# A change to a kernel

A Trainium2 kernel in raw Bass. Each change is traced through the code before it is run; then its result is given, and at the end why.

## The inputs

From the reference program:

~~~python
D_MODEL = 1024
BATCH = 1
SEQ = 256
DEPTH = 2
N_MEM = 256
N_A_LAYERS = DEPTH // 2
N_B_LAYERS = DEPTH - N_A_LAYERS
QBLOCK = 128
TOK_HEADS = 12
HEAD_DIM = 64
MEM_HEADS = 4
MEM_HEAD_DIM = 64
TOK_WIDTH = TOK_HEADS * HEAD_DIM
MEM_WIDTH = MEM_HEADS * MEM_HEAD_DIM
MIX_WIDTH = TOK_WIDTH + MEM_WIDTH
MLA_Q_RANK = 256
MLA_KV_RANK = 128
MLA_NOPE = 64
MLA_ROPE = 32
MLA_V = HEAD_DIM
ROPE_THETA = 10000.0
MLA_IN = MLA_Q_RANK + MLA_KV_RANK + MLA_ROPE + MEM_WIDTH
NSA_GROUPS = 2
NSA_HPG = TOK_HEADS // NSA_GROUPS
NSA_BRANCHES = 3
CMP_LEN = 32
CMP_STRIDE = 16
CMP_HIDDEN = 256
SEL_LEN = 64
SEL_TOPK = 16
WINDOW = 512
NSA_IN = TOK_WIDTH + TOK_HEADS * NSA_BRANCHES + MEM_WIDTH
NSA_KV = NSA_BRANCHES * 2 * NSA_GROUPS * HEAD_DIM
D_FF = 2816
DN_ALPHA = (2 * DEPTH) ** 0.25
DN_BETA = (8 * DEPTH) ** -0.25
LN_EPS = 1e-5
RMS_EPS = 1e-6
NEG = -1e30
FORCE_BONUS = 1e4
N_MIXERS = 2
N_A_LAYERS_2 = (DEPTH + N_MIXERS - 1) // N_MIXERS
N_B_LAYERS_2 = DEPTH // N_MIXERS
def setup_inputs(seed=0):
    out = dict(first_inputs(seed))
    for name, value in second_inputs(seed + 1).items():
        if name != "x":
            out[name + "_2"] = value
    return out
def setup_inputs(seed=0):
    import zlib
    import numpy as np
    out = dict(_drawn_inputs(seed))
    spreads = {}
    factors = {'mla_q_norm_g': 8.0,
     'mla_kv_norm_g': 8.0,
     'cmp_pos': 3.388,
     'cmp_b1': 8.0,
     'norm_g_2': 3.07,
     'hg_norm_g_2': 8.0,
     'lru_b_a_2': 50.492,
     'lru_b_x_2': 36.223,
     'final_g_2': 8.694,
     'lru_conv_b_2': 3.328}
    for name, (base, spread) in spreads.items():
        noise = np.random.default_rng([zlib.crc32(name.encode()), seed]).standard_normal(out[name].shape)
        drawn = base * np.exp(spread * noise) if base else spread * noise
        out[name] = __import__('jax').numpy.asarray(drawn.astype(out[name].dtype))
    for name, factor in factors.items():
        out[name] = (out[name] * factor).astype(out[name].dtype)
    return out
~~~

## The kernel

This version passes the check below. Parts that the changes do not touch are left out, as marked.

~~~python
import math
from contextlib import ExitStack
import numpy as np
import concourse.bass as bass
from concourse import mybir
F32 = mybir.dt.float32
U32 = mybir.dt.uint32
BF16 = mybir.dt.bfloat16
R32 = mybir.dt.float32r
ALU = mybir.AluOpType
ACT = mybir.ActivationFunctionType
AXIS = mybir.AxisListType
P = 128
T = 256
DM = 1024
KC = DM // P
TT = T // P
DEPTH = 2
D_FF = 2816
FT = D_FF // P
HEADS, HD = 12, 64
# ... lines 22 to 24 left out
CMP_LEN, CMP_STRIDE, CMP_HIDDEN = 32, 16, 256
N_CMP = (T - CMP_LEN) // CMP_STRIDE + 1
# ... lines 27 to 30 left out
PEER_HEADS, NKEYS, TOPK = 8, 128, 16
# ... lines 32 to 36 left out
PIECE = 2048
SLOTS = 6
HALF = PIECE // 2
LINE = 32
APART = 8
TILE_SLOTS = 6
Q_TILES = 2 * PEER_HEADS
U_TILES = Q_TILES
V_TILES = Q_TILES + NKEYS
LAYER_TILES = Q_TILES + 2 * NKEYS
N_TILES = DEPTH * LAYER_TILES
AHEAD = 3
# ... lines 49 to 56 left out
def piece_base(name):
    at = 0
    for part, n in STREAM:
        if part == name:
            return at
        at += n
    raise KeyError(name)
SPLIT = (("out0", 0, 4), ("out1", 0, 4), ("hg_out", 0, 4), ("lru_out", 1, 4))
def split_count(name, i, b):
    before = 0
    for part, first, end in SPLIT:
# ... lines 68 to 71 left out
PIECES_BEFORE = [piece_base("lru_in"), N_PIECES]
def columns(parts):
    at, where = 0, {}
# ... lines 75 to 86 left out
CMP_PITCH = 16
MEM_FILL = {1: (0, 6), 2: (6, 11), 3: (11, 16), 5: (16, 20), 6: (20, 24), 7: (24, 28), 8: (28, 32)}
GATE_PIECES = [0, 1, 2, 4]
LATE_PIECES = [3, 5, 6]
# ... lines 91 to 96 stand in the diff
LAYER_NORMS = 6
def turned(i):
    return i if i < LAYER_NORMS - 1 else i - 1
# ... lines 100 to 106 left out
class Chain:
# ... lines 108 to 113 left out
    def wait(self, n=None):
        self.engine.wait_ge(self.sem, self.n if n is None else n)
def build(nc, stream, tiles_in, keys_in, ada_in, c_in, xT_in, rows_in, tables_in, final_in, params_in, consts_in, attn_in,
          masks_in, out):
    ctx = ExitStack()
    with ctx:
# ... lines 120 to 122 left out
        def S(name):
            if name not in semaphores:
                semaphores[name] = ctx.enter_context(nc.semaphore(name))
            return semaphores[name]
        ring = sb("ring", [P, SLOTS, PIECE])
        ring_at = nc.sbuf_base - 4 * SLOTS * PIECE
        ring_low = nc.alloc_sbuf_tensor_at("ring_low", [P, SLOTS, PIECE], F32,
# ... lines 130 to 134 left out
        hT = sb("hT", [P, KC, T])
        out_rows = hT[:, :, :].rearrange("p (t c) w -> p t (c w)", t=TT)
        expert_src_low = nc.alloc_sbuf_tensor_at("expert_src_low", [P, KC, T], F32,
                                                 offset=nc.sbuf_base - 4 * KC * T)
        gated = sb("gated", [P, 4, T])
        hidden = sb("hidden", [P, 4, T])
        expert_src_high = nc.alloc_sbuf_tensor_at("expert_src_high", [P, KC, T], F32,
                                                  offset=nc.sbuf_base - 4 * KC * T)
# ... lines 143 to 192 left out
        hid_high = parts.take(4, T)
# ... lines 194 to 200 left out
        tile_high = dense.take(AHEAD, HALF)
# ... lines 202 to 265 left out
        Y = [ctx.enter_context(nc.psum_tensor(f"gather{i}", [P, 512], F32)) for i in range(4)]
        B = [ctx.enter_context(nc.psum_tensor(f"turn{i}", [P, 512], F32)) for i in range(4)]
        piece_loaded = [S(f"piece_loaded{i}") for i in range(SLOTS)]
        piece_done = S("piece_done")
        tile_loaded = [S(f"tile_loaded{i}") for i in range(TILE_SLOTS)]
        tile_done = S("tile_done")
        def mm(out, lhsT, rhs, start, stop):
            return nc.tensor.matmul(out, lhsT, rhs, start=start, stop=stop, skip_group_check=True)
        def arrive(pe, q, turns=0):
            pe.wait_ge(piece_loaded[q % SLOTS], 16 * (q // SLOTS + 1) + 16 * turns)
        def slot(q, *shape):
            v = ring[:, q % SLOTS, :]
            if len(shape) == 2:
                return v[:, 0:shape[0] * shape[1]].rearrange("p (a b) -> p a b", b=shape[1])
            return v[:, 0:math.prod(shape)].rearrange("p (a b c) -> p a b c", b=shape[1], c=shape[2])
        def low_mm(bank, q, b, k, start, stop):
            wl = ring_low[:, q % SLOTS, b * HALF + k * P:b * HALF + (k + 1) * P].bitcast(R32)
            return mm(bank[:, 0:T], wl, src_high[:, k, :].bitcast(R32), start, stop)
        def pair_mm(bank, i, b, k, start, stop):
            wh = w_high[:, 2 * (i % 2) + b, k * P:(k + 1) * P].bitcast(R32)
# ... lines 286 to 291 left out
        def split_home(name, i, b):
            if name in ("out0", "out1"):
                words = out_first if i == 0 else out_rest[:, i - 1, :]
            elif name == "hg_out":
                return hg_high[2 * i + b][:, :]
            else:
# ... lines 298 to 309 stand in the diff
            end = PIECES_BEFORE[l]
            return end - 1 - (end - 1 - home) % SLOTS
        def tile_words(t, memory=ring):
            return memory[:, tile_home(t), t % 2 * HALF:(t % 2 + 1) * HALF]
        def tile_mm(out, t, k, high, low, start, stop):
            cols = slice(k * P, (k + 1) * P)
            wh = tile_high[:, t % AHEAD, cols].bitcast(R32)
            wl = tile_words(t, ring_low)[:, cols].bitcast(R32)
            xh, xl = high.bitcast(R32), low.bitcast(R32)
            mm(out, wh, xh, start, False)
            mm(out, wh, xl, False, False)
            return mm(out, wl, xh, False, stop)
        def project_pair(q, bank, src, ready=None):
            w = slot(q, 2, KC, P)
            for f in range(2):
                for k in range(KC):
                    if f == 0 and ready is not None:
                        ready(k)
                    last = mm(bank[:, f * T:(f + 1) * T], w[:, f, k, :], src[:, k, :], k == 0, k == KC - 1)
            return last
# ... lines 330 to 336 stand in the diff
        def first_tile(e, k):
            if e < LAYER_NORMS:
                return S("first_s"), KC * e + k + 1
            n = 4 * (e - LAYER_NORMS) + k % 4 + 1
            return (S("first_v"), n) if k < 4 else (S("first_s"), KC * LAYER_NORMS + n)
# ... lines 342 to 350 left out
        def _(sp):
            def load(q, s):
                sp.dma_start(ring[:, s, :], stream[q]).then_inc(piece_loaded[s], 16)
            sp.dma_start(hT[:, :, :], xT_in).then_inc(S("x_loaded"), 16)
# ... lines 355 to 360 left out
            with sp.Fori(1, rounds) as i:
                for s in range(SLOTS):
                    sp.wait_ge(piece_done, i * SLOTS + (s + 1 - SLOTS))
                    load(i * SLOTS + s, s)
            for q in range(rounds * SLOTS, PIECES_BEFORE[0]):
                sp.wait_ge(piece_done, q - SLOTS + 1)
# ... lines 367 to 370 left out
            def experts(l):
                t0 = LAYER_TILES * l
                end = PIECES_BEFORE[l]
# ... lines 374 to 492 left out
        pr.at = BEFORE * T
# ... lines 494 to 508 left out
        def _(pe):
# ... lines 510 to 534 stand in the diff
                    last = nc.tensor.transpose(B[k // 4][:, k % 4 * P:(k % 4 + 1) * P],
                                               mod[:, at + k:at + k + 1].to_broadcast([P, P]), identity)
                last.then_inc(S("gates_spread"), 1)
            def ffn(m):
                q0 = piece_base(f"ffn{m}")
                t0 = FT * m
                w0 = part_base(m)
                def half(i, b, turns):
                    pe.wait_ge(S("low_ready"), w0 + 2 * i + b + 1 + 12 * turns)
                def up(i, n, turns=0):
                    for f in range(2):
                        half(i, f, turns)
                        if n >= 2:
                            pe.wait_ge(S("halves_summed"), 2 * (t0 + n - 2) + f + 1 + 8 * turns)
                        for k in range(KC):
                            last = split_mm(B[2 * (n % 2) + f], q0 + i, i, f, k)
                        last.then_inc(*((S("half_used"), 1) if f == 0 else (piece_done, 1)))
                def up_first():
                    def rest(f, k, first):
                        return low_mm(B[f], q0, f, k, first and k == 0, not first and k == KC - 1)
                    def both(f, k, first):
                        return pair_mm(B[f], 0, f, k, first and k == 0, not first and k == KC - 1)
                    if m == 0:
                        pe.wait_ge(S("source_ready"), KC)
                        for f in range(2):
                            pe.wait_ge(S("high_ready"), w0 + f + 1)
                            for k in range(KC):
                                both(f, k, True)
                        for f in range(2):
                            half(0, f, 0)
                            for k in range(KC):
# ... lines 566 to 583 stand in the diff
                    wl = ring_low[:, (q0 + i) % SLOTS, j * HALF:(j + 1) * HALF][:, cols].bitcast(R32)
                    hid = (hid_high if high else hid_low)[:, (n + j) % 4, tt * P:(tt + 1) * P].bitcast(R32)
                    out = Y[2 * tt + b][:, :]
                    last = mm(out, hid, wh, first, False)
                    return mm(out, hid, wl, False, False) if high else last
                def down(i, n, tile, turns=0, first=False):
                    for j in range(2):
# ... lines 591 to 596 left out
                        last.then_inc(*((S("half_used"), 1) if j == 0 else (piece_done, 1)))
# ... lines 598 to 643 left out
                def ready(k):
                    pe.wait_ge(S("mix_low"), PAIRS * m + k + 1)
# ... lines 646 to 668 left out
            def attend(m):
# ... lines 670 to 690 left out
                for n in range(len(us) + 4):
# ... lines 692 to 725 left out
                    if n >= 4:
# ... lines 727 to 733 left out
                        for r, half in enumerate(u["halves"]):
                            first = u["kind"] == "mla" or (r == 0 and u["tt"] != 1)
# ... lines 736 to 742 left out
            def ready_for(m, kind):
# ... lines 744 to 746 left out
                    return [("mem_ready", 2 * (m + 1))]
# ... lines 748 to 756 stand in the diff
                mm(B[3][:, T:2 * T], mean_mat, c_sq[:, 2, :], True, True).then_inc(S("latent_sums"), 1)
                mem_kv(0, 0, 4 * KC)
                q0 = piece_base("mla_up")
# ... lines 760 to 762 left out
                for i in range(6):
                    bank = B[i % 4]
# ... lines 765 to 787 left out
                for i in range(4):
# ... lines 789 to 791 left out
                              True, True)
# ... lines 793 to 801 stand in the diff
                    arrive(pe, q0 + i)
                    w = slot(q0 + i, 8, T)
# ... lines 804 to 838 left out
                                  w[:, 2, k * HD:(k + 1) * HD], k == 0, k == 1)
# ... lines 840 to 853 stand in the diff
                        for s in range(TT):
                            last = nc.tensor.transpose(Y[0][:, s * 64:s * 64 + HEADS * 3], gates_wide[:, s * P:(s + 1) * P],
# ... lines 856 to 861 stand in the diff
                    h = 2 * i + b
                    wh = hin_high[h % 4][:, k * P:(k + 1) * P].bitcast(R32)
# ... lines 864 to 870 stand in the diff
                    last.then_inc(*((S("half_used"), 1) if b == 0 else (piece_done, 1)))
# ... lines 872 to 881 stand in the diff
                    for b in range(2):
                        pe.wait_ge(S("low_ready"), part_base(4) + 2 * i + b + 1)
                        for k in range(KC):
                            last = product(i, b, k)
# ... lines 886 to 941 left out
            def out_by_source(name, src, src_low, ready, bank_free=None, native=0, tail=3):
# ... lines 943 to 948 left out
                def product(k, n):
                    out, tok, cols = Y[n][:, :], slice(n // 2 * P, (n // 2 + 1) * P), slice(n % 2 * 512, (n % 2 + 1) * 512)
                    if k < native:
                        return mm(out, src[:, k, tok], slot(q0 + k // 2, 2, DM)[:, k % 2, cols], k == 0, k == KC - 1)
                    xh, xl = expert_src_high[:, k, tok].bitcast(R32), src_low[:, k, tok].bitcast(R32)
                    wh = split_home(name, k // 2, k % 2)[:, cols].bitcast(R32)
                    wl = split_half(name, k // 2, k % 2, ring_low)[:, cols].bitcast(R32)
                    mm(out, xh, wh, k == 0, False)
                    mm(out, xh, wl, False, False)
                    return mm(out, xl, wh, False, k == KC - 1)
# ... lines 959 to 967 left out
                for n in range(4):
                    for k in range(KC - tail, KC):
# ... lines 970 to 972 left out
                        last = product(k, n)
                        if n == 3 and k % 2 == 1:
                            last.then_inc(piece_done, 1)
                    if n < 3:
# ... lines 977 to 987 stand in the diff
                    w = slot(q0 + GATE_PIECES[i], 8, 2, P)
                    for f in range(8):
                        n = 4 * i + f // 2
                        bank = B[n % 4]
# ... lines 992 to 1001 left out
                def late(j):
                    q = q0 + LATE_PIECES[j]
                    arrive(pe, q)
                    project_pair(q, Y[j], hT).then_inc(piece_done, 1)
# ... lines 1006 to 1015 left out
                keep_going(B[2], 14)
# ... lines 1017 to 1022 stand in the diff
                e0 = NKEYS * l
                g0 = N_GROUPS * l
                def scores(h):
# ... lines 1026 to 1030 left out
                    for j in range(4):
                        tt, hp = j // 2, 2 * h + j % 2
                        last = mm(Y[h % 4][:, j * P:(j + 1) * P], peer_qT[:, hp, tt * P:(tt + 1) * P],
# ... lines 1034 to 1053 stand in the diff
                    project(u0 + n, B[n % 3][:, 0:T], turns)
                def gates(j, turns=0):
# ... lines 1056 to 1062 left out
                def down_mm(n, tt, b, high, first=False):
                    t = v0 + n
                    cols = slice(b * HALF // 2, (b + 1) * HALF // 2)
                    vh = tile_high[:, t % AHEAD, cols].bitcast(R32)
                    vl = tile_words(t, ring_low)[:, cols].bitcast(R32)
                    hid = (expert_high if high else expert_low)[:, n % 4, tt * P:(tt + 1) * P].bitcast(R32)
                    out = Y[2 * tt + b][:, :]
# ... lines 1070 to 1076 stand in the diff
                    for tt in range(TT):
                        for b in range(2):
                            down_mm(n, tt, b, True, first)
                            last = down_mm(n, tt, b, False)
                    last.then_inc(tile_done, 1)
                def down_last():
# ... lines 1083 to 1093 left out
                    for b in range(2):
                        for n in range(NKEYS - 3, NKEYS):
                            last = passes(n, 1, b)
                            if b == 1:
                                last.then_inc(tile_done, 1)
# ... lines 1099 to 1141 left out
                down_last()
            pe.wait_ge(S("x_loaded"), 16)
# ... lines 1144 to 1172 stand in the diff
            def run(out, in_, func, **kw):
                return nc.scalar.activation(out, in_, func, **kw)
            def evacuate(i, tt, columns):
                for k in columns:
                    act.wait_ge(S("rows_turned"), turn_count(turned(i), tt, k))
                    run(hT[:, k, tt * P:(tt + 1) * P], turn_home(tt, k), ACT.Identity,
                        bias=offset_of(i, k), scale=gain_of(i, k)).then_inc(S(("first_s", "input_s")[tt]), 1)
# ... lines 1180 to 1236 left out
            def source_high(norm, src_high=src_high):
                def chunk(k):
                    if norm is not None:
                        e = turned(norm)
                        act.wait_ge(*first_tile(e, k))
                        act.wait_ge(S(("input_v", "input_s")[k // 4]), KC // 2 * e + k % 4 + 1)
                    run(src_high[:, k, :].bitcast(R32), hT[:, k, :], ACT.Copy).then_inc(S("source_high"), 1)
                return chunk
# ... lines 1245 to 1251 stand in the diff
                run(hin_high[h % 4][:, :].bitcast(R32), ring[:, q % SLOTS, b * HALF:(b + 1) * HALF], ACT.Copy)\
                    .then_inc(S("high_ready"), 1)
            def take_gate_rows(r):
                act.wait_ge(S("gates_spread"), r + 1)
# ... lines 1256 to 1271 stand in the diff
                    .then_inc(S("split_high"), 1)
# ... lines 1273 to 1288 stand in the diff
                        weight_high(q0 + i + 2, i, 1, turns)
                if m < ADA_STAGES:
                    act.wait_ge(S("c_loaded"), 16 * (m + 1))
                    run(c_row, c_row, ACT.Silu).then_inc(S("c_ready"), 1)
# ... lines 1293 to 1306 left out
            def mem_keys(m):
                act.wait_ge(piece_done, piece_base(f"mem{m}") + 1)
                run(k_mem[:, :, :], Y[1][:, :], ACT.Copy).then_inc(S("mem_ready"), 1)
            def mem_values(m):
                act.wait_ge(piece_done, piece_base(f"mem{m}") + 3)
                run(v_mem[:, :, :], Y[2][:, :], ACT.Copy).then_inc(S("mem_ready"), 1)
# ... lines 1313 to 1585 left out
            def peer(l):
# ... lines 1587 to 1590 left out
                def high(t, turns=0):
                    act.wait_ge(tile_loaded[tile_slot(t)], 16 * tile_turn(t) + 32 * turns)
                    run(tile_high[:, t % AHEAD, :].bitcast(R32), tile_words(t), ACT.Copy)\
                        .then_inc(S("tile_high"), 1)
                def done(t, turns=0):
                    act.wait_ge(tile_done, t + 1 + 12 * turns)
# ... lines 1597 to 1626 left out
                def down(n, turns=0):
                    if n + AHEAD >= NKEYS:
                        return
                    done(v0 + n, turns)
                    if n + AHEAD < NKEYS:
                        high(v0 + n + AHEAD, turns)
# ... lines 1633 to 1640 stand in the diff
                for h in range(8):
                    for f in range(2):
                        t = t0 + 2 * h + f
                        done(t)
# ... lines 1645 to 1654 left out
                for n in range(48, BEFORE):
# ... lines 1656 to 1659 left out
                    if n == BEFORE - 3:
                        for j in range(3):
                            act.wait_ge(S("choices_turned"), 3 * l + j + 1)
                            run(keyed[:, j, :], Y[j][:, 0:T], ACT.Copy).then_inc(S("keyed_ready"), 1)
# ... lines 1664 to 1691 left out
            attend(1)
# ... lines 1693 to 1700 stand in the diff
            rms_norm(8)
# ... lines 1702 to 1705 left out
        def _(dve):
# ... lines 1707 to 1710 left out
            def evacuate_first(i, k):
                dve.wait_ge(S("rows_turned"), turn_count(turned(i), 0, k))
                V.tensor_scalar(hT[:, k, 0:P], turn_home(0, k), gain_of(i, k), offset_of(i, k), ALU.mult, ALU.add)\
                    .then_inc(S("first_v"), 1)
            def evacuate(i, after=None):
                for k in range(4):
                    dve.wait_ge(S("rows_turned"), turn_count(turned(i), 1, k))
                    V.tensor_scalar(hT[:, k, P:T], turn_home(1, k), gain_of(i, k), offset_of(i, k), ALU.mult, ALU.add)\
                        .then_inc(S("input_v"), 1)
                    if after is not None and k >= 1:
                        after(k - 1)
                if after is not None:
                    for k in range(3, KC):
                        after(k)
            def split_low(name, i, b):
                dve.wait_ge(S("split_high"), split_count(name, i, b))
                V.tensor_tensor(split_half(name, i, b, ring_low).bitcast(R32), split_half(name, i, b, ring),
                                split_home(name, i, b), ALU.subtract).then_inc(S("split_low"), 1)
            def half(b):
                return slice(b * DM // 2, (b + 1) * DM // 2)
            def layer_stat(i, tt, b, ready):
                dve.wait_ge(*ready[2 * tt + b])
# ... lines 1733 to 1745 left out
            def layer_norm(i, ready, after=None):
                for tt in range(TT):
# ... lines 1748 to 1751 left out
                    for b in range(2):
                        V.tensor_scalar(n_rows[:, tt, half(b)], n_rows[:, tt, half(b)], moments[:, tt, 0:1],
                                        inverse[:, tt:tt + 1], ALU.subtract, ALU.mult).then_inc(S("normed"), 1)
# ... lines 1755 to 1839 left out
            def output(tt, b):
                V.scalar_tensor_tensor(out_rows[:, tt, half(b)], x_rows[:, tt, half(b)], rms_inverse[:, tt:tt + 1],
                                       final_row[:, half(b)], ALU.mult, ALU.mult).then_inc(S("output_ready"), 1)
            def source_low(stage, src_high=src_high, src_low=src_low):
                def chunk(k):
                    dve.wait_ge(S("source_high"), KC * stage + k + 1)
                    V.tensor_tensor(src_low[:, k, :].bitcast(R32), hT[:, k, :], src_high[:, k, :],
                                    ALU.subtract).then_inc(S("source_ready"), 1)
                return chunk
            def hin_rest(h):
                i, b = divmod(h, 2)
                s, cols = (piece_base("hg_in") + i) % SLOTS, slice(b * HALF, (b + 1) * HALF)
                dve.wait_ge(S("high_ready"), part_base(4) + h + 1)
                V.tensor_tensor(ring_low[:, s, cols].bitcast(R32), ring[:, s, cols], hin_high[h % 4][:, :],
                                ALU.subtract).then_inc(S("low_ready"), 1)
            def weight_low(stage, q, i, b, turns=0, loop=6):
                cols = slice(b * HALF, (b + 1) * HALF)
                dve.wait_ge(S("high_ready"), part_base(stage) + 2 * i + b + 1 + 2 * loop * turns)
                V.tensor_tensor(ring_low[:, q % SLOTS, cols].bitcast(R32), ring[:, q % SLOTS, cols],
# ... lines 1859 to 1865 stand in the diff
                V.tensor_copy(hid_high[:, n4, :].bitcast(R32), hidden[:, n4, :]).then_inc(S(high), 1)
                dve.wait_ge(S(high), n + 1)
                V.tensor_tensor(hid_low[:, n4, :].bitcast(R32), hidden[:, n4, :], hid_high[:, n4, :],
                                ALU.subtract).then_inc(S(ready), 1)
            def ffn(m):
# ... lines 1871 to 1876 left out
                def step(i, n, turns=0):
                    if m < ADA_STAGES:
                        ada_sum(i, turns)
                    if i + 2 < FFN_PIECES:
                        weight_low(m, q0 + i + 2, i + 2, 0, turns)
# ... lines 1882 to 1893 stand in the diff
                                               gated[:, n % 4, :], ALU.mult, ALU.mult)\
# ... lines 1895 to 1907 left out
            def mla():
# ... lines 1909 to 1931 left out
                for i in range(6):
                    bank = B[i % 4][:, :].rearrange("p (a t) -> p a t", t=T)
# ... lines 1934 to 2217 left out
            def lru():
# ... lines 2219 to 2280 left out
                for k in range(2, KC):
                    split_low("lru_out", k // 2, k % 2)
                    dve.wait_ge(S("out_high"), KC + k - 1)
                    V.tensor_tensor(lru_low[:, k, :].bitcast(R32), lru_out[:, k, :], expert_src_high[:, k, :],
                                    ALU.subtract).then_inc(S("out_low"), 1)
            class Lows:
# ... lines 2287 to 2293 stand in the diff
                    while self.t < t:
                        self.low(self.t)
                        self.t += 1
                def share(self, n):
                    self.owed += n
                    self.until(self.t + int(self.owed))
                    self.owed -= int(self.owed)
            def top16(rows, spare, top, index, n, lows):
# ... lines 2302 to 2310 left out
                each(lambda r: V.max_index(index(r)[:, 8:16], top(r)[:, 8:16], spare(r)))
            def peer(l):
                t0 = LAYER_TILES * l
# ... lines 2314 to 2320 stand in the diff
                lows.until(t0 + 6)
                for h in range(8):
# ... lines 2323 to 2459 left out
            nsa()
            attend(1)
# ... lines 2462 to 2469 stand in the diff
            rms_norm(8, 1, expert_ends(0))
            lru()
# ... lines 2472 to 2474 left out
        def _(pool):
# ... lines 2476 to 2481 left out
            def update_step(i, s):
                tt = s // 2
                if s == 0:
                    pool.wait_ge(S("table_loaded"), 16 * (i + 1))
                    pool.wait_ge(*((S("input_v"), 4 * (i + 1)) if i not in (1, 4) else
# ... lines 2487 to 2497 left out
            def update_rows(i):
                for s in range(4):
# ... lines 2500 to 2506 stand in the diff
                load(m, 0, 0)
                load(m, 1, 1)
                for i in range(2):
                    next_tile(m, i)
                done = 0
                if m == 1:
# ... lines 2513 to 2517 left out
                    done = 8
# ... lines 2519 to 2543 left out
    half = ROPE // 2
# ... lines 2545 to 2548 left out
        at = ATTN[name]
# ... lines 2550 to 2569 left out
    rows, cols = w.shape
# ... lines 2571 to 2590 left out
        gate, up = tiles(w_gu[:, :D_FF]), tiles(w_gu[:, D_FF:])
# ... lines 2592 to 2688 left out
~~~

## The check

Each version is built for the chip and then run in the instruction-level simulator with its race detector on. The run must end, and the outputs must be finite and agree with the reference within bounds. A version can fail by a data race, a semaphore race, a deadlock, NaN or inf, wrong values, a read of memory that it has not written, or a refusal by the build. The simulator fills memory that was never written with NaN and refuses most reads of bytes that still belong to an earlier tile. The race detector takes semaphore waits and drains, with what follows from them, as order. Queue order serves between TensorE's matmuls and transposes, except in the row-tile case below; on another engine it does not order a compute instruction's write after an earlier compute instruction's read, whatever the distance. It also counts as data races, when nothing orders them, two engines on one PSUM bank and 32-partition quadrant, reads included; two matmuls from different row tiles of one tiling mode into one bank and quadrant; and two Pool instructions in which different Q7 cores both read or both write the same 16 partitions, the cores being counted from each operand's start partition. A wait on an engine's compute instruction covers its earlier compute instructions. Most reads of SBUF or PSUM bytes last written under another tensor's name are refused, padding included.

## Change 1, to the kernel above

~~~diff
--- before.py
+++ after.py
@@ -91,6 +91,7 @@
 HG_LEVELS = [64, 32, 16, 8, 4, 2, 1, 0]
 N_MASKS = len(HG_LEVELS) * P
 FFN_PIECES = 33
+WHOLE = (1, 3, 4)
 ADA_TILES = 12 * KC
 ADA_STAGES = 3
 ADA_PER_STAGE = ADA_TILES // ADA_STAGES
@@ -298,12 +299,14 @@
                 words = lru_high[i - 1]
             return words[:, b * HALF:(b + 1) * HALF]
         def part_base(stage):
-            return 2 * FFN_PIECES * stage
+            return 2 * FFN_PIECES * stage - sum(s <= stage for s in WHOLE)
         def tile_slot(t):
             return t % LAYER_TILES % TILE_SLOTS
         def tile_turn(t):
             s = tile_slot(t)
             return t // LAYER_TILES * len(range(s, LAYER_TILES, TILE_SLOTS)) + t % LAYER_TILES // TILE_SLOTS + 1
+        def split_tile(t):
+            return t - t // LAYER_TILES
         def tile_home(t):
             return (tile_slot(t) // 2 + t // LAYER_TILES) % (TILE_SLOTS // 2)
         def last_piece(l, home):
@@ -330,7 +333,7 @@
         def turn_home(tt, k):
             bank = B[3] if tt == 1 and k < 2 else Y[2 * tt + k // 4]
             return bank[:, k % 4 * P:(k % 4 + 1) * P]
-        FILLERS = [(0, 11), (0, 8), (0, 8), (0, 8), (0, 8), (31, 3), (6, 11), (5, 11), (3, 11)]
+        FILLERS = [(0, 0), (0, 0), (0, 0), (0, 0), (0, 0), (31, 0), (6, 0), (5, 0), (3, 0)]
         TURN_ENDS = [(0, 3), (0, 7), (1, 1), (1, 3), (1, 7)]
         def turn_count(e, tt, k):
             return len(TURN_ENDS) * e + 1 + [end >= (tt, k) for end in TURN_ENDS].index(True)
@@ -510,25 +513,43 @@
             def keep_going(bank, products, left=identity, right=identity):
                 for _ in range(products):
                     mm(bank[:, 0:P], left, right, True, True)
-            def turn_rows(e):
+            def turn_rows(e, first, at=5):
                 before = FILLERS[e]
                 for tt in range(TT):
-                    if e == 2:
-                        keep_going(B[2], before[tt], hid_high[:, 0, 0:P].bitcast(R32), hid_high[:, 1, 0:P].bitcast(R32))
-                    else:
-                        keep_going(B[2], before[tt])
+                    keep_going(B[2], before[tt])
+                    if tt == 1:
+                        for k in range(at):
+                            first(0, k)
                     for k in range(KC):
                         if k % 4 == 0:
                             pe.wait_ge(S("normed"), 4 * e + 2 * tt + k // 4 + 1)
                         last = nc.tensor.transpose(turn_home(tt, k), n_rows[:, tt, k * P:(k + 1) * P], identity)
                         if (tt, k) in TURN_ENDS:
                             last.then_inc(S("rows_turned"), 1)
-            def normed(i):
+                for k in range(at, KC):
+                    first(0, k)
+                for k in range(KC):
+                    first(1, k)
+            def by_tile(i, bank, weights, done):
                 e = turned(i)
-                def ready(k):
-                    pe.wait_ge(*first_tile(e, k))
-                    pe.wait_ge(S(("input_v", "input_s")[k // 4]), KC // 2 * e + k % 4 + 1)
-                return ready
+                def first(tt, k):
+                    if tt == 0:
+                        pe.wait_ge(*first_tile(e, k))
+                    else:
+                        pe.wait_ge(S(("input_v", "input_s")[k // 4]), KC // 2 * e + k % 4 + 1)
+                    for f, words in enumerate(weights):
+                        last = mm(bank[:, f * T + tt * P:f * T + (tt + 1) * P], words(k), hT[:, k, tt * P:(tt + 1) * P],
+                                  k == 0 and f == 0 and tt == 0, k == KC - 1)
+                    if (tt, k) == (1, KC - 1) and done is not None:
+                        last.then_inc(done, 1)
+                return first
+            def pair_by_tile(i, q, bank):
+                arrive(pe, q)
+                w = slot(q, 2, KC, P)
+                return by_tile(i, bank, [lambda k, f=f: w[:, f, k, :] for f in range(2)], piece_done)
+            def half_by_tile(i, q):
+                arrive(pe, q)
+                return by_tile(i, B[0], [lambda k: ring[:, q % SLOTS, k * P:(k + 1) * P]], S("half_used"))
             def spread_gates(r):
                 at = 48 * (r // 2) + 24 * (r % 2) + 16
                 for k in range(KC):
@@ -566,18 +587,28 @@
                                 last = rest(f, k, False)
                             last.then_inc(*((S("half_used"), 1) if f == 0 else (piece_done, 1)))
                         return
-                    for f in range(2):
-                        half(0, f, 0)
+                    if m not in WHOLE:
+                        for f in range(2):
+                            half(0, f, 0)
+                        for k in range(KC):
+                            pe.wait_ge(S("source_high"), KC * m + k + 1)
+                            for f in range(2):
+                                rest(f, k, True)
+                        for k in range(KC):
+                            pe.wait_ge(S("source_ready"), KC * m + k + 1)
+                            for f in range(2):
+                                last = both(f, k, False)
+                                if k == KC - 1:
+                                    last.then_inc(*((S("half_used"), 1) if f == 0 else (piece_done, 1)))
+                        return
+                    half(0, 1, 0)
                     for k in range(KC):
                         pe.wait_ge(S("source_high"), KC * m + k + 1)
-                        for f in range(2):
-                            rest(f, k, True)
+                        rest(1, k, True)
                     for k in range(KC):
                         pe.wait_ge(S("source_ready"), KC * m + k + 1)
-                        for f in range(2):
-                            last = both(f, k, False)
-                            if k == KC - 1:
-                                last.then_inc(*((S("half_used"), 1) if f == 0 else (piece_done, 1)))
+                        last = both(1, k, False)
+                    last.then_inc(piece_done, 1)
                 def down_mm(i, n, j, tt, b, high, first=False):
                     cols = slice(b * HALF // 2, (b + 1) * HALF // 2)
                     wh = w_high[:, 2 * (i % 2) + j, cols].bitcast(R32)
@@ -748,9 +779,9 @@
                 return [("nsa_q_ready", 4), ("gates_ready", 1), ("shared_s", 4), ("shared_v", 8)]
             def mla_projections():
                 q0 = piece_base("mla_in")
-                for i in range(3):
+                for i in range(1, 3):
                     arrive(pe, q0 + i)
-                    project_pair(q0 + i, B[i], hT, normed(0) if i == 0 else None).then_inc(piece_done, 1)
+                    project_pair(q0 + i, B[i], hT).then_inc(piece_done, 1)
                 pe.wait_ge(S("latent_squares"), 1)
                 for k in range(2):
                     mm(B[3][:, 0:T], mean_mat, c_sq[:, k, :], k == 0, k == 1)
@@ -793,9 +824,8 @@
                     last.then_inc(heads_filled(n)[0], 1)
             def shared_keys():
                 q0 = piece_base("nsa_kv")
-                for i in range(2):
-                    arrive(pe, q0 + i)
-                    project_pair(q0 + i, B[i], hT, normed(2) if i == 0 else None).then_inc(piece_done, 1)
+                arrive(pe, q0 + 1)
+                project_pair(q0 + 1, B[1], hT).then_inc(piece_done, 1)
                 q0 = piece_base("cmp")
                 def hidden_rows(i):
                     j = i // 2
@@ -840,14 +870,12 @@
                 last.then_inc(piece_done, 1)
             def nsa_projections():
                 q0 = piece_base("nsa_in")
-                ready = normed(3)
                 arrive(pe, q0)
                 w = slot(q0, KC, HEADS * 3)
                 for k in range(KC):
-                    ready(k)
                     last = mm(B[2][0:HEADS * 3, 0:T], w[:, k, :], hT[:, k, :], k == 0, k == KC - 1)
-                last.then_inc(piece_done, 1)
-                for i in range(4):
+                last.then_inc(piece_done, 2)
+                for i in range(1, 4):
                     arrive(pe, q0 + 1 + i)
                     if i == 1:
                         pe.wait_ge(S("gates_copied"), 1)
@@ -856,6 +884,11 @@
                                                        identity[0:HEADS * 3, 0:HEADS * 3])
                         last.then_inc(S("gates_turned"), 1)
                     project_pair(q0 + 1 + i, B[i], hT).then_inc(piece_done, 1)
+            def nsa_first():
+                q = piece_base("nsa_in") + 1
+                arrive(pe, q)
+                w = slot(q, 2, KC, P)
+                return by_tile(3, B[0], [lambda k, f=f: w[:, f, k, :] for f in range(2)], None)
             def hgrn():
                 q0 = piece_base("hg_in")
                 def product(i, b, k):
@@ -864,7 +897,7 @@
                     wl = ring_low[:, (q0 + i) % SLOTS, b * HALF + k * P:b * HALF + (k + 1) * P].bitcast(R32)
                     xh, xl = expert_src_high[:, k, :].bitcast(R32), hin_low[:, k, :].bitcast(R32)
                     out = B[i % 4][:, b * T:(b + 1) * T]
-                    mm(out, wh, xh, k == 0 and (i > 0 or b == 0), False)
+                    mm(out, wh, xh, k == 0 and i > 0, False)
                     mm(out, wh, xl, False, False)
                     return mm(out, wl, xh, False, k == KC - 1)
                 def done(last, b):
@@ -872,10 +905,8 @@
                 pe.wait_ge(S("low_ready"), part_base(4) + 2)
                 for k in range(KC):
                     pe.wait_ge(S("source_ready"), KC * 4 + k + 1)
-                    for b in range(2):
-                        last = product(0, b, k)
-                        if k == KC - 1:
-                            done(last, b)
+                    last = product(0, 1, k)
+                done(last, 1)
                 for i in range(1, 12):
                     if i >= 4:
                         pe.wait_ge(S("hg_taken"), i - 3)
@@ -977,11 +1008,11 @@
                         last.then_inc(S("out_summed"), 1)
             def lru():
                 q0 = piece_base("lru_in")
-                for i in range(5):
+                for i in range(1, 5):
                     arrive(pe, q0 + i)
                     if i >= 4:
                         pe.wait_ge(S("lru_taken"), i - 3)
-                    project_pair(q0 + i, B[i % 4], hT, normed(8) if i == 0 else None).then_inc(piece_done, 1)
+                    project_pair(q0 + i, B[i % 4], hT).then_inc(piece_done, 1)
                 q0 = piece_base("lru_gates")
                 def gates(i):
                     arrive(pe, q0 + GATE_PIECES[i])
@@ -1017,6 +1048,10 @@
                 out_by_source("lru_out", lru_out, lru_low,
                               lambda k: pe.wait_ge(*((S("lru_mixed"), 1) if k < 2 else (S("out_low"), KC + k - 1))),
                               native=2)
+            def tile_by_tile(i, t):
+                pe.wait_ge(tile_loaded[tile_slot(t)], 16 * tile_turn(t))
+                words = tile_words(t)
+                return by_tile(i, B[0], [lambda k: words[:, k * P:(k + 1) * P]], tile_done)
             def peer(l):
                 t0 = LAYER_TILES * l
                 u0, v0 = t0 + U_TILES, t0 + V_TILES
@@ -1034,20 +1069,18 @@
                                   peer_keys[:, hp, :], True, True)
                     last.then_inc(S("peer_s_filled"), 1)
                 def project(t, out, turns=0):
-                    pe.wait_ge(S("tile_low"), t + 1 + 12 * turns)
+                    pe.wait_ge(S("tile_low"), split_tile(t) + 12 * turns)
                     for k in range(KC):
                         last = tile_mm(out, t, k, expert_src_high[:, k, :], expert_src_low[:, k, :],
                                        k == 0, k == KC - 1)
                     last.then_inc(tile_done, 1)
                 def project_first():
-                    pe.wait_ge(S("tile_low"), t0 + 2)
+                    pe.wait_ge(S("tile_low"), split_tile(t0 + 1))
                     for k in range(KC):
                         pe.wait_ge(S("source_ready"), KC * (5 + l) + k + 1)
-                        for f in range(2):
-                            last = tile_mm(B[0][:, f * T:(f + 1) * T], t0 + f, k, expert_src_high[:, k, :],
-                                           expert_src_low[:, k, :], k == 0 and f == 0, k == KC - 1)
-                            if k == KC - 1:
-                                last.then_inc(tile_done, 1)
+                        last = tile_mm(B[0][:, T:2 * T], t0 + 1, k, expert_src_high[:, k, :], expert_src_low[:, k, :],
+                                       False, k == KC - 1)
+                    last.then_inc(tile_done, 1)
                 def up(n, turns=0):
                     if n >= 3:
                         pe.wait_ge(S("expert_gelu"), e0 + n - 2 + 12 * turns)
@@ -1070,7 +1103,7 @@
                     last = mm(out, hid, vh, first, False)
                     return mm(out, hid, vl, False, False) if high else last
                 def down_ready(n, turns=0):
-                    pe.wait_ge(S("tile_low"), v0 + n + 1 + 12 * turns)
+                    pe.wait_ge(S("tile_low"), split_tile(v0 + n) + 12 * turns)
                     pe.wait_ge(S("expert_hidden"), e0 + n + 1 + 12 * turns)
                 def down(n, turns=0, first=False):
                     down_ready(n, turns)
@@ -1144,29 +1177,29 @@
             keep_going(Y[3], 7, hT[:, 0, 0:P], hT[:, 0, 0:P])
             ffn(0)
             pe.wait_ge(S("loaded"), 16 * 4)
-            turn_rows(turned(0))
+            turn_rows(turned(0), pair_by_tile(0, piece_base("mla_in"), B[0]))
             mla_projections()
             attend(0)
             mixer_out(0)
-            turn_rows(turned(1))
+            turn_rows(turned(1), half_by_tile(1, piece_base("ffn1")))
             ffn(1)
-            turn_rows(turned(2))
+            turn_rows(turned(2), pair_by_tile(2, piece_base("nsa_kv"), B[0]))
             shared_keys()
             ffn(2)
-            turn_rows(turned(3))
+            turn_rows(turned(3), nsa_first())
             nsa_projections()
             pe.wait_ge(S("nsa_q_ready"), 4)
             attend(1)
             mixer_out(1)
-            turn_rows(turned(4))
+            turn_rows(turned(4), half_by_tile(4, piece_base("ffn3")))
             ffn(3)
-            turn_rows(turned(6))
+            turn_rows(turned(6), half_by_tile(6, piece_base("hg_in")), 3)
             hgrn()
-            turn_rows(turned(7))
+            turn_rows(turned(7), tile_by_tile(7, 0))
             peer(0)
-            turn_rows(turned(8))
+            turn_rows(turned(8), pair_by_tile(8, piece_base("lru_in"), B[0]))
             lru()
-            turn_rows(turned(9))
+            turn_rows(turned(9), tile_by_tile(9, LAYER_TILES))
             peer(1)
         @block.scalar
         def _(act):
@@ -1245,7 +1278,7 @@
             def hin_half(h):
                 i, b = divmod(h, 2)
                 q = piece_base("hg_in") + i
-                if b == 0:
+                if b == 0 or h == 1:
                     arrive(act, q)
                 if h >= 4:
                     act.wait_ge(*hin_used(h - 4))
@@ -1256,16 +1289,16 @@
                 for b in range(2):
                     run(gate_rows[:, b * DM // 2:(b + 1) * DM // 2], B[b][:, :], ACT.Copy)\
                         .then_inc(S("gate_rows_ready"), 1)
-            def weight_high(q, i, b, turns=0):
-                if b == 0:
+            def weight_high(q, i, b, turns=0, first=False):
+                if b == 0 or first:
                     arrive(act, q, turns)
                 run(w_high[:, 2 * (i % 2) + b, :].bitcast(R32), ring[:, q % SLOTS, b * HALF:(b + 1) * HALF],
                     ACT.Copy).then_inc(S("high_ready"), 1)
             def first_weights(m):
                 q0 = piece_base(f"ffn{m}")
                 for i in range(2):
-                    for b in range(2):
-                        weight_high(q0 + i, i, b)
+                    for b in range(i == 0 and m in WHOLE, 2):
+                        weight_high(q0 + i, i, b, first=i == 0)
             def split_high(name, i, b):
                 arrive(act, piece_base(name) + i)
                 run(split_home(name, i, b).bitcast(R32), split_half(name, i, b, ring), ACT.Copy)\
@@ -1273,16 +1306,20 @@
             def ffn(m):
                 q0 = piece_base(f"ffn{m}")
                 def step(i, n, turns=0):
+                    whole = m in WHOLE and i == 0
                     gate, up = (None, None) if n is None else (B[2 * (n % 2)], B[2 * (n % 2) + 1])
                     if i + 2 < FFN_PIECES:
                         act.wait_ge(S("half_used"), FFN_PIECES * m + i + 1 + 6 * turns)
-                        if n is not None:
+                        if whole:
+                            run(gated[:, 0, :], gate[:, 0:T], ACT.Silu).then_inc(S("gate_ready"), 1)
+                        elif n is not None:
                             run(gated[:, n % 4, :], gate[:, T:2 * T], ACT.Copy).then_inc(S("rest_copied"), 1)
                         weight_high(q0 + i + 2, i, 0, turns)
                     if i < 31:
                         act.wait_ge(piece_done, q0 + i + 1 + 6 * turns)
                     if n is not None:
-                        run(hidden[:, n % 4, :], up[:, T:2 * T], ACT.Copy).then_inc(S("rest_copied"), 1)
+                        run(hidden[:, n % 4, :], up[:, T:2 * T], ACT.Copy).then_inc(S("rest_copied"), 2 if whole else 1)
+                    if n is not None and not whole:
                         act.wait_ge(S("halves_summed"), 2 * (FT * m + n) + 1 + 8 * turns)
                         run(gated[:, n % 4, :], gated[:, n % 4, :], ACT.Silu).then_inc(S("gate_ready"), 1)
                     if i + 2 < FFN_PIECES:
@@ -1633,8 +1670,7 @@
                     if n + 4 < NKEYS:
                         hidden_high(n + 4, turns)
                 act.wait_ge(piece_done, max(last_piece(l, (TILE_SLOTS + t % AHEAD) // 2) for t in (t0, t0 + 1)) + 1)
-                for t in range(t0, t0 + 2):
-                    high(t)
+                high(t0 + 1)
                 rms_norm(7 + 2 * l, source_high(7 + 2 * l, expert_src_high))
                 act.wait_ge(piece_done, PIECES_BEFORE[l])
                 high(t0 + 2)
@@ -1693,8 +1729,7 @@
             first_weights(3)
             layer_norm(4, source_high(4))
             ffn(3)
-            for h in range(2):
-                hin_half(h)
+            hin_half(1)
             layer_and_rms_norm()
             hgrn()
             peer(0)
@@ -1859,7 +1894,7 @@
                                 w_high[:, 2 * (i % 2) + b, :], ALU.subtract).then_inc(S("low_ready"), 1)
             def first_weights(m):
                 for i in range(2):
-                    for b in range(2):
+                    for b in range(i == 0 and m in WHOLE, 2):
                         weight_low(m, piece_base(f"ffn{m}") + i, i, b)
             def hidden_parts(n4, n, full, high, ready):
                 dve.wait_ge(S(full), n + 1)
@@ -1882,12 +1917,14 @@
                     if n is not None:
                         tile = FT * m + n + 4 * turns
                         gate, up = B[2 * (n % 2)], B[2 * (n % 2) + 1]
-                        dve.wait_ge(S("rest_copied"), 2 * tile + 1)
-                        V.tensor_tensor(gated[:, n % 4, :], gate[:, 0:T], gated[:, n % 4, :], ALU.add)\
-                            .then_inc(S("halves_summed"), 1)
+                        whole = m in WHOLE and i == 0
+                        if not whole:
+                            dve.wait_ge(S("rest_copied"), 2 * tile + 1)
+                            V.tensor_tensor(gated[:, n % 4, :], gate[:, 0:T], gated[:, n % 4, :], ALU.add)\
+                                .then_inc(S("halves_summed"), 1)
                         dve.wait_ge(S("rest_copied"), 2 * tile + 2)
                         V.tensor_tensor(hidden[:, n % 4, :], up[:, 0:T], hidden[:, n % 4, :], ALU.add)\
-                            .then_inc(S("halves_summed"), 1)
+                            .then_inc(S("halves_summed"), 2 if whole else 1)
                         dve.wait_ge(S("halves_summed"), 2 * tile + 2)
                         dve.wait_ge(S("gate_ready"), tile + 1)
                         V.scalar_tensor_tensor(hidden[:, n % 4, :], hidden[:, n % 4, :], 0.5,
@@ -2287,7 +2324,7 @@
                 def __init__(self, t):
                     self.t, self.owed = t, 0.0
                 def low(self, t, turns=0):
-                    dve.wait_ge(S("tile_high"), t + 1 + 12 * turns)
+                    dve.wait_ge(S("tile_high"), split_tile(t) + 12 * turns)
                     V.tensor_tensor(tile_words(t, ring_low).bitcast(R32), tile_words(t), tile_high[:, t % AHEAD, :],
                                     ALU.subtract).then_inc(S("tile_low"), 1)
                 def until(self, t):
@@ -2314,7 +2351,7 @@
                 u0, v0 = t0 + U_TILES, t0 + V_TILES
                 e0 = NKEYS * l
                 g0 = N_GROUPS * l
-                lows = Lows(t0)
+                lows = Lows(t0 + 1)
                 lows.until(t0 + 2)
                 name, r = (("hg_out", 0), ("lru_out", 2))[l]
                 rms_norm(7 + 2 * l, r, out_ends(name, 2 + l), source_low(5 + l, expert_src_high, expert_src_low))
@@ -2462,8 +2499,7 @@
             first_weights(3)
             layer_norm(4, out_ends("out1", 1), source_low(3))
             ffn(3)
-            for h in range(2):
-                hin_rest(h)
+            hin_rest(1)
             layer_and_rms_norm(ends(3))
             hgrn()
             peer(0)
@@ -2500,7 +2536,7 @@
                     update_step(i, s)
             for m in range(ADA_STAGES):
                 if m > 0:
-                    pool.wait_ge(S("high_ready"), part_base(m) + 1)
+                    pool.wait_ge(S("high_ready"), part_base(m) + (2 if m in WHOLE else 1))
                 else:
                     pool.wait_ge(S("x_loaded"), 16)
                 pool.dma_start(c_row, c_in).then_inc(S("c_loaded"), 16)
~~~

### Trace

1. The hunks in order.
   - `WHOLE = (1, 3, 4)` is new, and `part_base` subtracts one per whole stage.
   - `split_tile` is new and renumbers `tile_high`/`tile_low`.
   - FILLERS all become zero for tt 1, and for tt 0 in e 0 to 4.
   - `turn_rows(e, first, at)` interleaves products. `by_tile`, `pair_by_tile` and `half_by_tile` read `hT` into B[0] and increment `piece_done` or `half_used`.
   - `up_first` does only f=1 (B[1]) for whole stages.
   - `mla_projections`, `shared_keys` and `lru` start at piece 1.
   - `nsa_projections` increments `piece_done` by 2, and `nsa_first` is new.
   - `hgrn` does only b=1 of piece 0.
   - `tile_by_tile` is new. `project_first` does only tile t0+1.
   - The turn calls get their new arguments.
   - ACT: `hin_half`, `weight_high`, `first_weights`, the ffn step and `high(t0 + 1)` skip the first half or tile.
   - DVE: the same skips, `halves_summed` incremented by 2, and `Lows(t0 + 1)`.
   - Pool: the `high_ready` wait for stage 1 becomes +2.

2. Do the `high_ready`/`low_ready` counts agree? Stage 0 gives 66. Stage 1 has base 66-1=65, and half (0,1) waits 67, which is its first increment. Stage 1 ends at 131, and `part_base(2)`=132-1=131. Stage 2 ends at 197. Stage 3 has base 198-2=196, and half (0,1) waits 198. It ends at 262. Stage 4 has base 264-3=261, and half (0,1) waits 263. All agree. Pool's stage 1 wait is 65+2=67, which exists.

3. Tile counts: LAYER_TILES is 16+256=272. Layer 0: tile 1 waits `split_tile(1)`=1, and tile 271 waits 271. Layer 1: tile 273 waits 272, its first increment. Middle tile 400 waits 399. Since `down_ready` uses the same function, these are consistent.

4. Does the whole ffn step keep its waits? ACT waits `half_used` 33m+1, incremented by `half_by_tile` at (1,7). It writes `gated[:,0,:]` from B[0] with Silu, then copies `up` with `rest_copied` +2. DVE waits 2*tile+2, adds, and increments `halves_summed` by 2. PE's n=2 product into B[0] waits `halves_summed` 2*t0+1. That comes after DVE's add, which waited on ACT's copy, which covers ACT's earlier Silu read of B[0]. The bank is therefore free. `gate_ready` still rises by one per tile.

5. PSUM bits. `by_tile` sets start only at k=0, f=0, tt=0. The Trainium skill's PSUM page says the first flagged matmul clears bits over the whole bank on the quadrants written, and later unflagged ones overwrite where the bit is clear. So f=1 and tt=1 columns begin by overwriting. In `hgrn`, product (0,1,0) has start False into B[0][:, 256:512], whose bits are clear. `project_first` likewise starts False into columns 256:512. Between these the transposes go to Y[0..3] and B[3], never B[0]. The sums are sound.

6. `nsa_first` has no `done`. The `piece_done` increment of 2 after piece nsa_in covers both pieces, and the PE has read both by then. The count reaches q0+2 as before. Closed by `last.then_inc(piece_done, 2)`.

7. Does interleaving block the PE? `first(0, k)` before the tt=1 transposes waits for tile 0 evacuation, which needs `rows_turned` at (0,3) and (0,7), both earlier in the PE's order. The printed `evacuate` and `evacuate_first` wait on nothing more. The callers' order (ACT lines 1180 to 1236) is left out.

8. The new reads are of `hT`. Who overwrites `hT` next? For ffn1 and ffn3 the source parts go to `src_high`/`src_low`, and the printed lines do not show where those sit. For the peer norms the DVE uses `source_low(5 + l, expert_src_high, expert_src_low)`. The allocation reads `hT = sb("hT", [P, KC, T])`, then, after a mere view, `expert_src_low = nc.alloc_sbuf_tensor_at(..., offset=nc.sbuf_base - 4 * KC * T)`. `hT` takes 4*8*256=8192 bytes per partition, and the offset backs up exactly 8192. Thus `expert_src_low[:, k, :]` is the very bytes of `hT[:, k, :]`. The subtraction is done in place.

9. Before the change the PE did not read `hT` for tiles in peer: `project_first` read `expert_src_high` and `expert_src_low` after `source_ready`. Now `tile_by_tile(7, 0)` makes the PE read `hT[:, k, tt*P:(tt+1)*P]`. Is the DVE write ordered after this? `chunk(k)` waits only `S("source_high") >= KC * stage + k + 1`. For k=0, stage 5 that is 41. ACT's `source_high` chunk waits `first_tile(e, k)` and `input_v`/`input_s`, which are evacuation counts from ACT and DVE, not from the PE.

10. Could `rows_turned` provide the order? DVE calls `after(0)` after evacuating k=1 of tt=1, which waited a turn of tt=1. That turn follows the PE's `first(0, 0..4)`, so those five reads are covered. But `first(0, 5..7)` and all of `first(1, 0..7)` are issued after the last transpose (1,7), and `rows_turned` has no later increment. Their only increment is `tile_done` at (1,7), which `chunk` does not wait for.

11. By hand, k=0: DVE evacuates `hT[:, 0, 128:256]` and `input_v` rises. ACT copies to `expert_src_high[:,0,:]` and `source_high` reaches 41. DVE then writes `expert_src_low[:,0,:]`. Meanwhile the PE must pass `first(0,5)`, `(0,6)`, `(0,7)` before it reads `hT[:,0,128:256]`. Both accesses need the same evacuation, and neither waits on the other. For k=7 the same holds: ACT's `source_high` 48 releases the DVE write, while the PE is free to read `hT[:,7,:]` at any time. If the DVE gets ahead, the PE reads the remainder under the wrong name; if it does not, the pair is still unordered. The same recurs for `tile_by_tile(9, LAYER_TILES)`.

12. Remaining places. The tile 0 ring bytes are reloaded only after `tile_done`, as far as the printed lines go, and DVE no longer writes tile 0 through `ring_low`, so PE reads them under `ring`. `range(i == 0 and m in WHOLE, 2)` is legal Python. The fp32 weight and moving operands match each other in type. In hg_in, `hin_low`'s home is left out.

13. Weighing: counts, bits and banks hold. The fault is DVE's in-place write of `expert_src_low` over `hT` while PE's new `by_tile` products still read `hT`, on every schedule without an ordering wait. A refused read under another tensor's name is possible only where DVE leads. The forecast is a data race in SBUF, met at the first peer norm.

Verdict before the run: it fails with a data race (chance of passing: 8 in 100).

### Result

The version read memory that it had not written, or went out of bounds.

~~~text
RuntimeError: Attempt to read data for sbuf tensor hT (id: 11) accessed memory that's potentially conflicting with
  - expert_src_low_50 (line 138, 
~~~

## Trying a fix

Steps 8 to 11 found this fault. The message refuses a read of `hT` (id 11) because its bytes conflict with `expert_src_low_50`, allocated at line 138; the rest is cut. A repair must hold both peer calls' subtractions until `tile_by_tile` ends, but start that wait only after evacuation, which `first(1, k)` itself needs.

~~~diff
--- before.py
+++ after.py
@@ -2355,5 +2355,9 @@
                 lows.until(t0 + 2)
                 name, r = (("hg_out", 0), ("lru_out", 2))[l]
-                rms_norm(7 + 2 * l, r, out_ends(name, 2 + l), source_low(5 + l, expert_src_high, expert_src_low))
+                rms_norm(7 + 2 * l, r, out_ends(name, 2 + l))
+                source_rest = source_low(5 + l, expert_src_high, expert_src_low)
+                dve.wait_ge(tile_done, t0 + 1)
+                for k in range(KC):
+                    source_rest(k)
                 lows.until(t0 + 6)
                 for h in range(8):
~~~

The last `tile_by_tile` product raises `tile_done` to `t0 + 1`, which covers every earlier PE read of `hT`. VectorE has then evacuated all its chunks, so the PE's `input_v` waits can pass and no cycle is visible. `source_ready` keeps its eight increments. The left-out body of `rms_norm` is a risk, though `rms_norm(8, 1, expert_ends(0))` also omits the callback. A second fault hidden by this one, perhaps around `hin_low`, remains possible; passing is more likely than not. Chance of passing: 77 in 100.

The patched version passed the check.

The run confirms that the SBUF conflict is gone at both `peer` calls and that left-out `rms_norm` works without the callback; the patched version was not run on a chip. The fault is cured with more order than needed. "must hold both peer calls' subtractions until `tile_by_tile` ends" is too strong: beyond its `source_high` wait, chunk k needs only `first(0, k)` and `first(1, k)` finished. Given up is the overlap of the subtractions with evacuation and with those products.

## Why change 1 failed

Two names for the same bytes do not order their users: when the users are on two engines, the write under one name needs a wait that follows from the last read under the other. Bass leaves such cross-engine waits to the kernel. Before the change PE had no `hT` products for these two norms; `project_first` waited `source_ready` and read only the split parts.

A chip would be exposed too: the Trainium skill's architecture overview calls unsynchronised concurrent access to one memory a real hazard. Wherever VectorE led, PE would multiply remainders instead of `hT` (not run).

The trace in hindsight. Steps 8 to 11 reached the true pair. Step 13 forecast the wrong kind of failure: it called the refused read "possible only where DVE leads" and ranked the race above it, without asking who leads. Step 11 had already left that open with "If the DVE gets ahead".

The printed code points that way. After `(1, 7)` is transposed, PE still issues three `first(0, k)` and eight `first(1, k)` products in order, while VectorE may write chunk 0 once it has evacuated k=1 of the second row tile and ScalarE has copied. PE's read of `hT[:, 0, P:T]` stands behind the remaining transposes and three products, so a VectorE lead was plausible. The exact timing is not derivable from the page, so in step 13 only the weighting was at fault.

Step 1 also misstates FILLERS: the first entries of e 0 to 4 were already zero; only the second entries change.

To carry over. When a change adds a reader of a tensor that shares bytes with a later, differently named tensor, check that the overwriting engine waits, directly or through other waits, for that reader's completion. If it does not, compare how far each stands from the bytes, since the refused read may be reported instead of the race.
